# A change to a kernel

A Trainium2 kernel in raw Bass. Each change is traced through the code before it is run; then its result is given, and at the end why.

## The inputs

From the reference program:

~~~python
D_MODEL = 1024
BATCH = 1
SEQ = 1024
DEPTH = 1
N_META = 16
D_CONV = D_MODEL
CONV_WIDTH = 31
HG_HEADS = 8
HG_DK = 128
HG_DV = D_MODEL // HG_HEADS
D_HK = HG_HEADS * HG_DK
D_HV = HG_HEADS * HG_DV
CHUNK = 64
EPS = 1e-6
SPLIT_SIZES = (D_CONV, D_CONV, D_CONV, D_HK, D_HK, D_HV, D_HV, D_MODEL, D_MODEL)
D_IN = D_CONV * 3 + D_HK * 2 + D_HV * 2 + D_MODEL * 2
_first_inputs = first_inputs
_narrow_inputs = first_inputs
LEFT_CHUNKS = 8
BAND = (LEFT_CHUNKS + 1) * CHUNK
ATT_HEAD_DIM = 64
ATT_HEADS = D_MODEL // 128
ATT_WIDTH = ATT_HEADS * ATT_HEAD_DIM
REL_CLIP = 128
CONV_CH = D_MODEL // 4
CONV_K = 3
SG_WIDTH = D_MODEL // 4
SG_GROUPS = 4
SG_GROUP_DIM = SG_WIDTH // SG_GROUPS
SG_BLOCK = 128
GROUP_DIM = 64
MIX_WIDTH = ATT_WIDTH + CONV_CH + SG_WIDTH
N_GROUPS = MIX_WIDTH // GROUP_DIM
IN_WIDTH = 3 * ATT_WIDTH + 3 * CONV_CH + 2 * SG_WIDTH
D_FF = 4 * D_MODEL
_first_inputs_2 = second_inputs
_narrow_inputs_2 = second_inputs
D_MIX = D_MODEL
OFF_Q = 0
def setup_inputs(seed=0):
    out = dict(first_inputs(seed))
    for name, value in second_inputs(seed + 1).items():
        if name != "x":
            out[name + "_2"] = value
    for name, value in third_inputs(seed + 2).items():
        if name != "x":
            out[name + "_3"] = value
    return out
def setup_inputs(seed=0):
    import zlib
    import numpy as np
    out = dict(_drawn_inputs(seed))
    spreads = {}
    factors = {'rel_bias_2': 2.765}
    for name, (base, spread) in spreads.items():
        noise = np.random.default_rng([zlib.crc32(name.encode()), seed]).standard_normal(out[name].shape)
        drawn = base * np.exp(spread * noise) if base else spread * noise
        out[name] = __import__('jax').numpy.asarray(drawn.astype(out[name].dtype))
    for name, factor in factors.items():
        out[name] = (out[name] * factor).astype(out[name].dtype)
    return out
~~~

## The kernel

This version passes the check below. Parts that the changes do not touch are left out, as marked.

~~~python
from contextlib import ExitStack
import numpy as np
import concourse.bass as bass
from concourse import mybir
F = mybir.dt.float32
FR = mybir.dt.float32r
I32 = mybir.dt.int32
ACT = mybir.ActivationFunctionType
ALU = mybir.AluOpType
AX = mybir.AxisListType.X
ADD, SUB, MUL, MAX, MIN = ALU.add, ALU.subtract, ALU.mult, ALU.max, ALU.min
COPY, SQUARE, EXP, SQRT = ACT.Copy, ACT.Square, ACT.Exp, ACT.Sqrt
P = 128
D_MODEL = 1024
T = 1024
KT = 8
META = 16
TM = T + META
TAPS = 31
HIST = TAPS - 1
EPS = 1e-6
# ... lines 22 to 26 left out
BAND = 640
# ... lines 28 to 47 left out
SGU, QKV, SHORT, OUT2, MLP2 = 100, 108, 120, 126, 138
# ... lines 49 to 58 left out
def down_at(base, g, j, hf=0):
# ... lines 60 to 66 left out
POOL_ORDER = (0, 1, 2, 6, 7, 3, 4, 5)
# ... lines 68 to 72 left out
    def tick(self, *key, by=1):
        self.n += by
        assert not self.draft or key not in self.at, key
        self.at[key] = self.n
        return self.sem, by
    def __call__(self, *key):
        return self.sem, (self.at.get(key, 1) if self.draft else self.at[key])
class Transfers:
    def __init__(self, signals):
        self.signals, self.n = signals, 0
    def turn(self):
        s = self.signals[self.n % len(self.signals)]
        self.n += 1
        return s, (s.sem, s.n) if s.n else None
# ... lines 87 to 93 left out
        self.loaded, self.stored = self.loads.done, self.stores.done
        self.hi, self.lo = new("weight_hi"), new("weight_lo")
        self.gemm, self.h_used = new("product_done"), new("tile_used")
        self.h_hi, self.h_lo_v, self.h_lo_p = new("tile_hi"), new("tile_lo_dve"), new("tile_lo_pool")
        self.ev, self.ev_v = new("evacuated_act"), new("evacuated_dve")
        self.sq, self.acc_v, self.acc_p = new("squares"), new("sums_dve"), new("sums_pool")
        self.tok, self.root, self.inv = new("token_sums"), new("token_roots"), new("token_inverses")
        self.bc, self.row, self.nrm = new("rows_spread"), new("rows_kept"), new("normed")
# ... lines 102 to 107 left out
        self.gn_pe, self.gn_act, self.gn_dve = new("group_sums"), new("group_act"), new("group_dve")
        self.at_pe, self.at_act, self.at_dve = new("attention_products"), new("attention_act"), new("attention_dve")
        self.sc_dve = new("short_conv_dve")
# ... lines 111 to 114 left out
class Banks:
    def __init__(self, aps):
        self.aps, self.freed, self.n, self.at = list(aps), [None] * len(aps), 0, {}
    def take(self, key, until):
        s = self.n % len(self.aps)
        self.n += 1
        old, self.freed[s], self.at[key] = self.freed[s], until, self.aps[s]
        return self.aps[s], old
    def of(self, *key):
        return self.at[key]
    def only(self, *aps):
        self.aps, self.freed, self.n = list(aps), [None] * len(aps), 0
class Side:
    def __init__(self):
        self.jobs = []
    def turn(self, n=1):
        for _ in range(n):
            if self.jobs:
                try:
                    next(self.jobs[0])
                except StopIteration:
                    self.jobs.pop(0)
    def add(self, job):
        self.jobs.append(job)
        return job
    def finish(self, job):
        while job in self.jobs:
            self.turn()
# ... lines 143 to 145 left out
def pause(n):
    for _ in range(n):
        yield
# ... lines 149 to 154 left out
def flat(ap):
    return ap.rearrange("p a b -> p (a b)")
# ... lines 157 to 163 left out
def program(nc, A, tables, draft):
# ... lines 165 to 168 left out
    def sb(name, shape, dt=F, scope=ctx):
        return scope.enter_context(nc.sbuf_tensor(name, shape, dt))
# ... lines 171 to 173 left out
    hh = sb("hh", [P, KT, TM], FR)
    hl = sb("hl", [P, KT, TM], FR)
# ... lines 176 to 179 left out
    O = X = MX = Y = B0 = sb("B0", [P, KT, T])
    psum = ctx.enter_context(nc.psum_tensor("psum", [P, 8, 512], F))
# ... lines 182 to 202 left out
    with ExitStack() as s:
        Cb = sb("Cb", [P, KT, T], F, s)
        av = sb("av", [P, 2, HIST + T], F, s)
# ... lines 206 to 211 left out
    with ExitStack() as s:
        qa = sb("qa", [P, 2, T], F, s)
        ka = sb("ka", [P, 2, T], F, s)
        va = sb("va", [P, 2, T], F, s)
        oa = sb("oa", [P, 8, 128], F, s)
        bias = sb("bias", [P, 2, BAND], F, s)
# ... lines 218 to 225 stand in the diff
        sgw = sb("sgw", [P, 4, 128], F, s)
        sgc = sb("sgc", [P, 3, 256], F, s)
# ... lines 228 to 239 left out
    with ExitStack() as s:
# ... lines 241 to 245 left out
        row = sb("row", [4, 2, T], F, s)
# ... lines 247 to 270 left out
    def V(name, i=0, n=1):
        return vec[:, VECS[name][0] + i:VECS[name][0] + i + n]
# ... lines 273 to 275 left out
    ident, ones = C("ident"), C("ones")
    selA8 = C("selA8").rearrange("p (h m) -> p h m", h=8)
    selB8 = C("selB8", 8).rearrange("p (h m) -> p h m", h=8)
# ... lines 279 to 291 stand in the diff
    def spent(i):
        return c.gemm(i, 1 if i in DOWN else 0)
    def free_tile(ver, k):
        last = POOL_ORDER[-1] if ver == "cat" else KT - 1
# ... lines 296 to 298 left out
    def side_of(ap, hf):
        return ap[:, hf * 512:(hf + 1) * 512]
    def on_pool(ver, k):
        return k in GP_TILES and (ver, k) != ("mix", 5)
    def gn_sq(k):
# ... lines 304 to 313 stand in the diff
    def up_buf(tmp6, u):
# ... lines 315 to 328 left out
    def xr_of(m, *hf):
        if not hf:
            return av[:, m % 2, 0:T]
        n = m - 4 + 4 * hf[0]
        return av[:, n // 2 % 2, n % 2 * 512:n % 2 * 512 + 512]
    def square_of(m):
# ... lines 335 to 342 stand in the diff
    CAT_ORDER = (0, 1, 2, 6, 7, 5, 3, 4)
    POOLS = (3, 2, 1, 0)
    def mixed(k):
        return c.at_act("mx", k) if k < 4 else c.gn_dve("y", k - 4, 1)
    def tensor():
        pe = nc.tensor
        side = Side()
        def grab(ring, key, until):
            x, old = ring.take(key, until)
            if old:
                pe.wait_ge(*old)
            return x
        split_in = set()
        def three(pr, hd, i, k, kw, first, final, xh, xl, off, halves=(0, 1)):
            s = i % 2
            if (i, kw // 4) not in split_in:
                split_in.add((i, kw // 4))
                pe.wait_ge(*c.lo(i, kw // 4))
            a, b = wh[:, s, kw * 128:(kw + 1) * 128], wl[:, s, kw * 128:(kw + 1) * 128]
            if hd is not None:
                parts = [(pr[:, j, 0:REST], HEAD + j * REST, REST) for j in range(2)]
                lead = [(hd[:, 0:HEAD], 0, HEAD)]
                groups = [parts, lead] if first else [parts + lead]
            else:
                groups = [[(pr[:, j, :], off + j * 512, 512) for j in halves]]
            for g in groups:
                for n, (w, x) in enumerate(((a, xh), (b, xh), (a, xl))):
                    for out, c0, width in g:
                        ins = pe.matmul(out, w, x[:, k, c0:c0 + width], start=first and n == 0, stop=final and n == 2)
            return ins
        def gemm(i, until, lead=None, ready=None, last=False, order=tuple(range(KT))):
            pr = grab(pairs, (i, 0), until)
            hd = grab(head, (i,), lead) if lead else None
            for n, k in enumerate(order):
                if ready:
                    pe.wait_ge(*low_done(ready, k))
                ins = three(pr, hd, i, k, k, n == 0, n == KT - 1, hh, hl, META)
                if last and n < KT - 1:
                    ins.then_inc(*c.h_used.tick(i, k))
                if n < KT - 1:
                    side.turn()
            ins.then_inc(*c.gemm.tick(i, 0))
            side.turn()
        def gemm_half(i, hf, until, ver=None):
            pr = grab(pairs, (i, 0), until)
            for k in range(KT):
                if ver:
                    pe.wait_ge(*low_done(ver, k, hf))
                ins = three(pr, None, i, k, k, k == 0, k == KT - 1, hh, hl, META, (hf,))
                if k < KT - 1:
# ... lines 393 to 398 stand in the diff
                k = order[n]
                if n == 0:
                    prs[e] = grab(pairs, (i + e, 0), untils[e])
# ... lines 402 to 417 left out
        def spread(st, slot, meta=False):
# ... lines 419 to 524 left out
        job = None
# ... lines 526 to 564 left out
        job = None
# ... lines 566 to 615 left out
        for hf in range(2):
# ... lines 617 to 620 left out
        def group_norm(ks):
# ... lines 622 to 632 left out
            for k in ks:
                for g in range(2):
                    x = grab(aux, ("gb", k, g), c.gn_dve("y", k, g))
                    pe.wait_ge(*c.gn_dve("r", ks[0], g))
                    pe.matmul(x, selB4[:, k, :], R[:, g * 512:(g + 1) * 512],
                              start=True, stop=True).then_inc(*c.gn_pe.tick("row", k, g))
                yield
        def spatial():
# ... lines 641 to 650 left out
            for m in range(2):
                for g in range(2):
                    x = grab(aux, ("mix", m, g), c.sp_dve("add", m, g))
                    pe.wait_ge(*c.sp_dve("b", 7))
                    for b_ in range(4):
                        for n in range(2):
                            ins = pe.matmul(x[64 * n:64 * n + 64, b_ * 128:(b_ + 1) * 128],
                                            vg[:, 4 * g + b_, (2 * m + n) * 64:(2 * m + n + 1) * 64],
                                            sgw[:, 2 * m + n, :], start=True, stop=True)
                    ins.then_inc(*c.sp_pe.tick("mix", m, g))
                    yield
# ... lines 662 to 726 stand in the diff
            for n in range(4):
                until = c.ev("sv", n, hf) if n < 2 else c.ev("su", n - 2, hf)
                gemm_half(SGU + 4 * hf + n, hf, until, "nx2" if n == 0 else None)
            if hf == 0:
# ... lines 731 to 754 stand in the diff
        duo(OUT2, "mix", [c.ev_v("x2", 0), c.ev_v("x2", 1)], order=MIX_ORDER)
# ... lines 756 to 770 left out
        for hf in range(2):
# ... lines 772 to 816 left out
        for hf in range(2):
            last_downs(MLP2, hf, hdh, hdl)
            side.add(rest_square("n6", hf))
        for hf in range(2):
# ... lines 821 to 900 left out
        job = None
# ... lines 902 to 948 left out
        for hf in range(2):
# ... lines 950 to 976 left out
    def scalar():
        se = nc.scalar
        side = Side()
        done = [0]
        def split(n):
            while done[0] <= min(n, NSLAB - 1):
                i = done[0]
                done[0] += 1
                s = i % 2
                se.wait_ge(*c.weight_in[s](i))
                if i >= 2:
                    se.wait_ge(*spent(i - 2))
                se.activation(wh[:, s, :], raw[:, s, :], COPY).then_inc(*c.hi.tick(i))
        def slab(i):
            split(i + 1)
            side.turn(KT)
# ... lines 993 to 1010 left out
        def roots(st, slot, func, meta=False, **kw):
# ... lines 1012 to 1118 left out
        job = None
# ... lines 1120 to 1204 left out
        job = None
# ... lines 1206 to 1275 left out
        def squares_out(m, *hf):
            se.wait_ge(*c.ev_v("out", m, *hf))
            for n, (st, scale) in enumerate((("o1", 1.0), ("o2", V("final_g", m)))):
                dst, x = out_square(m, n), X[:, m, :]
                if m > 3:
                    se.wait_ge(*(c.acc_v(st, 4, *hf) if m == 7 else c.acc_v(st, m - 3)))
                    dst, x = side_of(dst, *hf), side_of(x, *hf)
                se.activation(dst, x, SQUARE, scale=scale).then_inc(*c.sq.tick(st, m, *hf))
        def roots_out(hf):
            ra, rb = (rr[:, z, 4 * hf:4 * hf + 4] for z in range(2))
            se.wait_ge(*c.tok("o", hf))
            se.activation(ra, aux.of("tok", "o", hf)[:, 0:4], SQRT, scale=1.0 / 1024,
                          bias=EPS).then_inc(*c.root.tick("o1", hf))
# ... lines 1289 to 1314 left out
        def group_norm(ks, ready, slot_free, rows_free):
            for n, k in enumerate(ks):
                se.wait_ge(*ready[n])
                se.wait_ge(*slot_free[n])
                se.activation(gn_sq(k), MX[:, 4 + k, :], SQUARE).then_inc(*c.gn_act.tick("sq", k))
                yield
            se.wait_ge(*c.gn_pe("sum", ks[-1]))
            if rows_free:
                se.wait_ge(*rows_free)
            for g in range(2):
                se.activation(group_rows(ks)[:, g * 512:(g + 1) * 512], aux.of("gs", ks[0], g)[0:8, :], SQRT,
                              scale=1.0 / 64, bias=EPS).then_inc(*c.gn_act.tick("root", ks[0], g))
            yield from pause(5 + len(ks))
        def spatial():
            for g in range(2):
                yield from pause(2 if g == 0 else 5)
                for m in range(2):
                    se.wait_ge(*c.sp_pe("t", m, g))
                    se.activation(vg[:, 4 * g:4 * g + 4, 128 * m:128 * (m + 1)], chunks(aux.of("sv", m, g), 4),
                                  COPY).then_inc(*c.sp_act.tick("t", m, g))
# ... lines 1335 to 1337 left out
            se.activation(bag[:, :, 1:2], bag[:, :, 1:2], SQRT, scale=1.0, bias=EPS).then_inc(*c.sp_act.tick("sd"))
            yield
            yield from pause(8 + 8 + 4)
            yield from group_norm([2, 3], [c.sp_dve("mul", 0, 1), c.sp_dve("mul", 1, 1)],
# ... lines 1342 to 1382 stand in the diff
            x = pairs.of(i, 0)[:, hf, :]
            if n < 2:
                se.activation(vg[:, 4 * hf:4 * hf + 4, 128 * m:128 * (m + 1)], chunks(x, 4),
                              ACT.Gelu).then_inc(*c.ev.tick("sv", m, hf))
            else:
                se.wait_ge(*c.stored("xs", 6 + m, hf))
                se.activation(side_of(MX[:, 6 + m, :], hf), x, ACT.Gelu).then_inc(*c.ev.tick("su", m, hf))
# ... lines 1390 to 1395 left out
        job = side.add(spatial())
        for n in range(4):
            slab(SGU + 4 + n)
            gates_in(n, 1)
        for j in range(4):
# ... lines 1401 to 1441 stand in the diff
        high("mix", 7, MX[:, 7, :], mixed(7))
        duo(OUT2)
        side.drain()
        def square(st, m, ready, *hf):
            se.wait_ge(*ready)
            dst, x = square_5(st, m), X[:, m, :]
# ... lines 1448 to 1451 left out
            if hf:
                dst, x = side_of(dst, *hf), side_of(x, *hf)
            se.activation(dst, x, SQUARE).then_inc(*c.sq.tick(st, m, *hf))
        def half_mean_root(st, hf):
            se.wait_ge(*c.tok(st, hf))
            se.activation(rr[:, 0, 4 * hf:4 * hf + 4], aux.of("tok", st, hf)[:, 0:4], SQRT, scale=1.0 / 1024,
                          bias=EPS).then_inc(*c.root.tick(st, hf))
        def mlp_high(k, hf):
            half_high("ff2", k, hf, half_slot(xn, k), c.nrm("ff2", k, hf))
        def relu_half(base, tmp6, u, hf):
            se.wait_ge(*c.gemm(base + 4 * hf + u, 0))
            if 4 * hf + u > 5:
                se.wait_ge(*c.ml_dve("lo", base, u - 2, 0))
            se.activation(up_half(tmp6, u, hf), pairs.of(base + 4 * hf + u, 0)[:, hf, :],
                          ACT.Relu).then_inc(*c.ev.tick("up", base, u, hf))
        def first_ups(base, tmp6, xh, high):
            def up_high(u, hf):
                se.wait_ge(*c.ml_dve("sq", base, u, hf))
# ... lines 1470 to 1530 left out
        for hf, tiles in ((0, ((), (), (), ())), (1, ((), (0, 1), (2, 3, 4), (5, 6)))):
# ... lines 1532 to 1624 left out
        job = side.add(mlstm(0))
# ... lines 1626 to 1752 left out
    def vector():
        ve = nc.vector
        side = Side()
# ... lines 1756 to 1766 left out
        def inverse(st, slot, meta=False):
# ... lines 1768 to 1797 left out
        ve.tensor_tensor(lbv[:, 0, :], lbv[:, 1, :], lbv[:, 2, :], ADD).then_inc(*c.small.tick("sum"))
# ... lines 1799 to 1847 left out
                        ve.tensor_tensor(dst, src, m, MUL).then_inc(*c.hg_dve.tick("A", h, lv, g))
# ... lines 1849 to 1903 left out
        job = None
# ... lines 1905 to 1942 left out
            def add(k):
                ve.wait_ge(*c.sq("cs", k))
                if k > 1:
                    ve.wait_ge(*c.acc_v("cs", k - 1))
                ve.tensor_tensor(accc[:, :], accc[:, :], tmp[:, (23 + k) % 3, :], ADD).then_inc(*c.acc_v.tick("cs", k))
# ... lines 1948 to 1979 left out
        job = None
# ... lines 1981 to 2124 left out
                    ve.scalar_tensor_tensor(y, y, V("gg2", 4 + k), aux.of("gb", k, g), MUL,
                                            MUL).then_inc(*c.gn_dve.tick("y", k, g))
                yield
        def spatial():
# ... lines 2129 to 2137 left out
            ve.reciprocal(bag[:, :, 1:2], bag[:, :, 1:2]).then_inc(*c.sp_dve.tick("inv"))
            yield
            ve.wait_ge(*c.sp_dve("inv"))
            ve.wait_ge(*c.loaded("sgc"))
            for i in range(8):
# ... lines 2143 to 2145 left out
                ve.tensor_tensor(vg[:, i, :], vg[:, i, :], sgc[:, 0, :], MUL).then_inc(*c.sp_dve.tick("g", i))
                ve.wait_ge(*c.sp_dve("g", i))
                ve.tensor_tensor(vg[:, i, :], vg[:, i, :], sgc[:, 1, :], ADD).then_inc(*c.sp_dve.tick("b", i))
                yield
            yield from pause(8)
            for m in range(2):
                for g in range(2):
# ... lines 2153 to 2156 left out
                    ve.tensor_tensor(chunks(u, 4), chunks(aux.of("mix", m, g), 4),
                                     sgc[:, 2:3, m * 128:(m + 1) * 128].to_broadcast([P, 4, 128]),
                                     ADD).then_inc(*c.sp_dve.tick("add", m, g))
                    ve.wait_ge(*c.ev("su", m, g))
                    ve.wait_ge(*c.sp_dve("add", m, g))
# ... lines 2162 to 2211 stand in the diff
                         C("tri").rearrange("p (o t) -> p o t", o=1).to_broadcast([P, 4, 128]),
                         MUL).then_inc(*c.sp_dve.tick("ws"))
        ve.memset(zb[:, 0:2], 0.0).then_inc(*c.sp_dve.tick("pad"))
# ... lines 2215 to 2221 stand in the diff
            yield from group_norm([m])
        for m in range(2):
# ... lines 2224 to 2232 stand in the diff
            for n in (1, 2):
                ve.wait_ge(*c.sc_dve("tap", m, n - 1))
                key = ("tap", m, 1) if n == 1 else ("c", m)
# ... lines 2236 to 2242 stand in the diff
                    low("mix", k, MX[:, k, :])
            ve.wait_ge(*c.ev("bg", m))
            ve.wait_ge(*c.sc_dve("c", m))
            ve.tensor_tensor(y, y, gt[:, 0, :], MUL).then_inc(*c.sc_dve.tick("y", m))
# ... lines 2247 to 2252 left out
        def mixed_in(m, *hf):
            i, x, b = OUT2 + m + (4 * hf[0] if hf else 0), X[:, m, :], xb_of(m)
            ve.wait_ge(*c.gemm(i, 0))
            ve.wait_ge(*c.loaded("xb", m))
# ... lines 2257 to 2260 left out
        def add_mean_square(st, m, *hf):
            acc, y = acc5[:, :], square_5(st, m)
            ve.wait_ge(*c.sq(st, m, *hf))
# ... lines 2264 to 2311 left out
            ve.tensor_tensor(q, q, q, MUL).then_inc(*c.ml_dve.tick("sq", base, u, *hf))
            ve.wait_ge(*c.ml_act("hi", base, u, *hf))
            ve.tensor_tensor(xl, q, fp(xh), SUB).then_inc(*c.ml_dve.tick("lo", base, u, *hf))
# ... lines 2315 to 2344 left out
        for hf, tiles in ((0, {}), (1, {2: (0, 1), 3: (2,), 4: (3, 4), 5: (5,), 6: (6, 7)})):
# ... lines 2346 to 2399 left out
            ve.tensor_scalar(i_, i_, -1.0, None, MUL).then_inc(*c.gt_dve.tick("nm"))
# ... lines 2401 to 2507 left out
        job = None
# ... lines 2509 to 2531 left out
                ve.tensor_tensor(q[:, w:], src[:, w:], src[:, 0:T - w], ADD).then_inc(*c.pl_dve.tick("sum", g, t))
# ... lines 2533 to 2678 left out
            ve.tensor_tensor(x, x, aux.of("row", "m2", hf), SUB).then_inc(*c.nrm.tick("m2", k, hf))
# ... lines 2680 to 2753 left out
        side = Side()
        done = [0]
        def split(n):
            while done[0] <= min(n, NSLAB - 1):
                i = done[0]
                done[0] += 1
                s = i % 2
                gp.wait_ge(*c.hi(i))
                for p in range(2):
                    a = slice(p * 512, (p + 1) * 512)
                    gp.tensor_tensor(wl[:, s, a], raw[:, s, a], fp(wh[:, s, a]), SUB).then_inc(*c.lo.tick(i, p))
        def slab(i):
            split(i + 1)
            side.turn(KT)
# ... lines 2768 to 2822 left out
        job = None
# ... lines 2824 to 2840 left out
        job = None
# ... lines 2842 to 2917 left out
    def sync():
        sp = nc.sync
        side = Side()
# ... lines 2921 to 2928 left out
        def load(key, out, in_):
            s, before = c.loads.turn()
            if before:
                sp.wait_ge(*before)
            sp.dma_start(out, in_).then_inc(*s.tick(*key, by=16))
# ... lines 2934 to 2938 left out
        def slab(i, last=False):
            fetch(i + 2)
            side.turn(KT - 1)
            if last:
                fetch(i + 3)
            side.turn()
# ... lines 2945 to 2989 left out
        def branch(base, name, source, freed):
            load((name, 0), av[:, 0, 0:T], source(0))
            duo(base)
            for m in range(8):
                if m < 7:
                    sp.wait_ge(*freed(m - 1))
# ... lines 2996 to 3014 left out
        for n, (m, hf) in enumerate(tiles):
# ... lines 3016 to 3021 left out
        def keep(*ks):
# ... lines 3023 to 3037 stand in the diff
        load(("sgw",), flat(sgw[:, :, :]), A["sgw"])
        load(("sgc",), flat(sgc[:, :, :]), A["sgc"])
        fetch(SGU + 7)
        keep_half(6, 1)
        keep_half(7, 1)
# ... lines 3043 to 3055 stand in the diff
        sp.wait_ge(*c.stored("xs", 0))
        load(("xb", 0), xs0[:, :], XS[0])
# ... lines 3058 to 3081 left out
        for hf in range(2):
# ... lines 3083 to 3194 left out
    bias = I["rel_bias_2"][0][:, rel]
# ... lines 3196 to 3212 left out
_INS = ("xin", "wts", "vec", "cst", "masks", "bias", "sgw", "sgc", "w_pool")
# ... lines 3214 to 3221 left out
        A = {n: nc.dram_tensor("in_" + n, arrays["in_" + n].shape, F, kind="ExternalInput").ap() for n in _INS}
# ... lines 3223 to 3227 left out
~~~

## The check

Each version is built for the chip and then run in the instruction-level simulator with its race detector on. The run must end, and the outputs must be finite and agree with the reference within bounds. A version can fail by a data race, a semaphore race, a deadlock, NaN or inf, wrong values, a read of memory that it has not written, or a refusal by the build. The simulator fills memory that was never written with NaN and refuses most reads of bytes that still belong to an earlier tile.

## Change 1, to the kernel above

~~~diff
--- before.py
+++ after.py
@@ -218,8 +218,8 @@
         pp = sb("pp", [P, 3, BAND], F, s)
         pt = sb("pt", [P, 2, BAND], F, s)
         st2 = sb("st2", [P, 4, 8], F, s)
-        ss2 = sb("ss2", [P, 8], F, s)
-        rsum = sb("rsum", [P, 2, 8], F, s)
+        ss2 = sb("ss2", [P, 16], F, s)
+        rsum = sb("rsum", [P, 16], F, s)
         zb = sb("zb", [P, T + 2], F, s)
         gt = sb("gt", [P, 2, T], F, s)
         vg = sb("vg", [P, 8, 256], F, s)
@@ -279,13 +279,15 @@
     selA4 = C("selA4").rearrange("p (t m) -> p t m", t=4)
     selB4 = C("selB4", 8).rearrange("p (t m) -> p t m", t=4)
     pairs = Banks([psum[:, 0:2, :], psum[:, 2:4, :]])
+    lanes = Banks([psum[:, 2, :], psum[:, 3, :]])
     head = Banks([psum[:, 4, :]])
     aux = Banks([psum[:, 5, :], psum[:, 6, :], psum[:, 7, :]])
-    S, TL, PT, OUT = psum[:, 4:6, :], psum[:, 5, 128:256], psum[:, 6, :], psum[:, 7, :]
+    S = [flat(psum[:, 4 * hd:4 * hd + 2, :]) for hd in range(2)]
+    OUT = S[0][:, 640:768]
+    PT = [flat(psum[:, 6:8, :])[:, 0:640], flat(psum[:, 6:8, :])[:, 640:1024], S[1][:, 640:896]]
     LB, OML = lbv[:, 1, :], lbv[:, 2, :]
     i_, f_, a_, u_, w_ = row[:, 0, :], row[:, 1, :], pb[0:4, 0, :], pb[0:4, 1, :], h3[0:4, :]
     shf = kd3[0:4, :]
-    osq = vg[:, :, 0:64]
     decay = work[:, 4, :]
     def lev(lv):
         return work[:, lv % 4, 0:T]
@@ -304,10 +306,9 @@
         return gt[:, 0 if k == 2 else 1, :]
     def group_rows(ks):
         return zb[0:8, 2:] if 2 in ks else qa[0:8, 0, :]
-    def pp_slot(j, n):
-        return pp[:, (16 * j + n) % 3, :]
-    def pt_slot(j, n):
-        return pt[:, (16 * j + n) % 2, :]
+    def pp_slot(n, hd):
+        z = 2 * (n % 2) + hd
+        return pp[:, z, :] if z < 3 else flat(vg[:, :, :])[:, 0:BAND]
     def gate_buf(m):
         return (sg[:, 1, 0:T], sg[:, 1, 0:T], sg[:, 1, 0:T], sg[:, 1, 0:T], av[:, 0, 0:T], av[:, 1, 0:T],
                 sg[:, 1, 0:T], av[:, 0, 0:T])[m]
@@ -335,8 +336,10 @@
         return t7[:, (0, 0, 1, 3, 4, 5, 0, 1)[m], :] if m else acc7[:, :]
     sums = t7[:, 2, :]
     def keys(i):
-        n = min(BAND, 128 * (i % 8 + 1))
-        return n, 128 * (i % 8 + 1) - n
+        n = min(BAND, 128 * (i + 1))
+        return n, 128 * (i + 1) - n
+    def turned(n, hd):
+        return min(384, keys(n)[0]) if hd else keys(n)[0]
     taps = flat(psum[:, 6:8, :])
     KEEP_X = (6, 7, 4, 5, 0, 1, 2, 3)
     MIX_ORDER = (0, 1, 2, 3, 4, 6, 7, 5)
@@ -393,6 +396,15 @@
                     side.turn()
             ins.then_inc(*c.gemm.tick(i, 0))
             side.turn()
+        def gemm_halves(i, untils):
+            for hf in range(2):
+                grab(lanes, (i, hf), untils[hf])
+                for k in range(KT):
+                    ins = three(psum[:, 2:4, :], None, i, k, k, k == 0, k == KT - 1, hh, hl, META, (hf,))
+                    if k < KT - 1:
+                        side.turn()
+                ins.then_inc(*(c.gemm.tick(i, 0) if hf else c.gemm.tick(i, "left")))
+                side.turn()
         def duo(i, ver, untils, lead=None, order=tuple(range(KT))):
             prs, hds = [None, None], [None, None]
             for e, n in duo_steps():
@@ -662,65 +674,59 @@
             yield from group_norm([2, 3])
         def attention(j):
             s = j % 2
-            sp = flat(S)
-            if j:
-                pe.wait_ge(*c.at_act("mx", j - 1))
             pe.wait_ge(*c.ev("av", j))
             for n in range(8):
-                ins = pe.transpose(sp[:, n * 128:(n + 1) * 128], va[:, s, n * 128:(n + 1) * 128], ident)
+                ins = pe.transpose(S[1][:, n * 128:(n + 1) * 128], va[:, s, n * 128:(n + 1) * 128], ident)
             ins.then_inc(*c.at_pe.tick("vT", j))
             yield
-            for n in range(18):
-                if n < 16:
-                    hd, i = n // 8, n % 8
+            for n in range(10):
+                if n < 8:
                     nk, k0 = keys(n)
-                    lo = 64 * hd
                     if n == 0:
                         pe.wait_ge(*c.at_act("vT", j))
+                        if j:
+                            pe.wait_ge(*c.at_act("mx", j - 1))
                     else:
-                        pe.wait_ge(*c.at_dve("max", j, n - 1))
-                    if nk > 512 and n >= 2 and keys(n - 2)[0] > 512:
-                        pe.wait_ge(*c.at_act("tail", j, n - 2))
-                    for a0 in range(0, nk, 512):
-                        wd = min(512, nk - a0)
-                        ins = pe.matmul(sp[:, a0:a0 + wd], qa[lo:lo + 64, s, i * 128:(i + 1) * 128],
-                                        ka[lo:lo + 64, s, k0 + a0:k0 + a0 + wd], start=True, stop=True)
+                        pe.wait_ge(*c.at_dve("max", j, n - 1, 1))
+                    for a0 in range(0, nk, 256):
+                        wd = min(256, nk - a0)
+                        for hd in range(2):
+                            lo = 64 * hd
+                            ins = pe.matmul(S[hd][:, a0:a0 + wd], qa[lo:lo + 64, s, n * 128:(n + 1) * 128],
+                                            ka[lo:lo + 64, s, k0 + a0:k0 + a0 + wd], start=True, stop=True)
                     ins.then_inc(*c.at_pe.tick("qk", j, n))
-                if n >= 2:
-                    m = n - 2
-                    hd, i = m // 8, m % 8
-                    nk = min(BAND, 128 * (i + 1))
-                    kt = i + 1 - nk // 128
-                    pe.wait_ge(*c.at_act("pT", j, m))
-                    if m == 0 and j:
-                        pe.wait_ge(*c.at_dve("o", j - 1, 1))
-                    if m == 8:
-                        pe.wait_ge(*c.at_dve("o", j, 0))
-                    for b_ in range(nk // 128):
-                        a0 = (kt + b_) * 128 + 64 * hd
-                        ins = pe.matmul(OUT[:, 64 * i:64 * i + 64], pt_slot(j, m)[:, b_ * 128:(b_ + 1) * 128],
-                                        va[:, s, a0:a0 + 64], start=(b_ == 0), stop=(b_ == nk // 128 - 1))
-                    ins.then_inc(*c.at_pe.tick("pv", j, m))
-                if 1 <= n < 17:
+                yield
+                for hd in range(2):
+                    if n >= 2:
+                        m = n - 2
+                        nk, k0 = keys(m)
+                        pe.wait_ge(*c.at_act("pT", j, m, hd))
+                        if hd == 0 and m:
+                            pe.wait_ge(*c.at_dve("o", j, m - 1))
+                        if hd and nk > 384:
+                            pe.wait_ge(*c.at_dve("pT", j, m))
+                        for b_ in range(nk // 128):
+                            a0 = k0 + b_ * 128 + 64 * hd
+                            ins = pe.matmul(OUT[:, 64 * hd:64 * hd + 64], pt[:, hd, b_ * 128:(b_ + 1) * 128],
+                                            va[:, s, a0:a0 + 64], start=(b_ == 0), stop=(b_ == nk // 128 - 1))
+                        if hd:
+                            ins.then_inc(*c.at_pe.tick("pv", j, m))
+                    yield
+                if 1 <= n < 9:
                     m = n - 1
-                    nk = min(BAND, 128 * (m % 8 + 1))
-                    p = pp_slot(j, m)
-                    pe.wait_ge(*c.at_act("exp", j, m))
-                    if nk > 512:
-                        pe.transpose(TL, p[:, 512:640], ident).then_inc(*c.at_pe.tick("tail", j, m))
-                    if m:
-                        pe.wait_ge(*c.at_act("pT", j, m - 1))
-                    elif j:
-                        pe.wait_ge(*c.at_act("pT", j - 1, 15))
-                    for b_ in range(min(512, nk) // 128):
-                        ins = pe.transpose(PT[:, b_ * 128:(b_ + 1) * 128], p[:, b_ * 128:(b_ + 1) * 128], ident)
-                    ins.then_inc(*c.at_pe.tick("pT", j, m))
+                    nk = keys(m)[0]
+                    for hd in range(2):
+                        pe.wait_ge(*c.at_act("exp", j, m, hd))
+                        for b_ in range(nk // 128):
+                            x, z = (PT[2], b_ - 3) if hd and b_ > 2 else (PT[hd], b_)
+                            ins = pe.transpose(x[:, z * 128:(z + 1) * 128],
+                                               pp_slot(m, hd)[:, b_ * 128:(b_ + 1) * 128], ident)
+                        ins.then_inc(*c.at_pe.tick("pT", j, m, hd))
                 yield
-            yield
-            yield
-            pe.wait_ge(*c.at_dve("tn", j, 1))
+            yield from pause(4)
+            pe.wait_ge(*c.at_dve("tn", j))
             for i in range(8):
-                ins = pe.transpose(sp[:, i * 128:(i + 1) * 128], oa[:, i, :], ident)
+                ins = pe.transpose(S[0][:, i * 128:(i + 1) * 128], oa[:, i, :], ident)
             ins.then_inc(*c.at_pe.tick("mx", j))
         job = None
         for hf in range(2):
@@ -731,24 +737,34 @@
                 side.drain()
                 job = side.add(spatial())
         for j in range(4):
-            gemm(QKV + 3 * j, c.ev("aq", j))
-            gemm(QKV + 3 * j + 1, c.ev("ak", j))
-            gemm(QKV + 3 * j + 2, c.ev("av", j))
+            for n, name in enumerate(("aq", "ak", "av")):
+                if j:
+                    gemm_halves(QKV + 3 * j + n, [c.ev(name, j, 0), c.ev(name, j)])
+                else:
+                    gemm(QKV + n, c.ev(name, 0))
             side.finish(job)
             if j == 0:
                 for point in aux.freed:
                     pe.wait_ge(*point)
+                lanes.freed = [c.ev("ak", 0), c.ev("ak", 0)]
+                assert pairs.n % 2 == 1
             job = side.add(attention(j))
         def tile_norm(m):
             pe.wait_ge(*c.at_act("mx", 3))
             yield from group_norm([m])
         for m in range(2):
             i = SHORT + 3 * m
-            gemm(i, c.ev("cg", m))
-            gemm(i + 1, c.ev_v("xh", m))
-            gemm(i + 2, c.ev("bg", m), last=(m == 1))
+            gemm_halves(i, [c.ev("cg", m, 0), c.ev("cg", m)])
             if m == 0:
+                gemm_halves(i + 1, [c.ev_v("xh", m, 0), c.ev_v("xh", m)])
+                gemm_halves(i + 2, [c.ev("bg", m, 0), c.ev("bg", m)])
+                side.finish(job)
                 side.add(tile_norm(0))
+            else:
+                pairs.only(psum[:, 0:2, :], psum[:, 2:4, :])
+                pairs.freed = [c.at_act("mx", 3), c.ev("cg", 1)]
+                gemm(i + 1, c.ev_v("xh", m))
+                gemm(i + 2, c.ev("bg", m), last=True)
         side.drain()
         side.add(pause(1))
         side.add(tile_norm(1))
@@ -1342,41 +1358,38 @@
                                   [c.sp_dve("mul", 1, 0), c.sp_dve("mul", 1, 1)], None)
         def attention(j):
             s = j % 2
-            sp = flat(S)
             se.wait_ge(*c.at_pe("vT", j))
-            se.activation(va[:, s, :], sp, COPY).then_inc(*c.at_act.tick("vT", j))
-            yield
-            for n in range(18):
-                if 1 <= n < 17:
-                    m = n - 1
-                    nk, _ = keys(m)
-                    q = pt_slot(j, m)
-                    if m >= 2:
-                        se.wait_ge(*c.at_pe("pv", j, m - 2))
-                    elif j:
-                        se.wait_ge(*c.at_pe("pv", j - 1, 14 + m))
-                    if nk > 512:
-                        se.wait_ge(*c.at_pe("tail", j, m))
-                        se.activation(q[:, 512:640], TL, COPY).then_inc(*c.at_act.tick("tail", j, m))
-                    se.wait_ge(*c.at_pe("pT", j, m))
-                    w3 = min(512, nk)
-                    se.activation(q[:, 0:w3], PT[:, 0:w3], COPY).then_inc(*c.at_act.tick("pT", j, m))
-                if n < 16:
-                    nk, _ = keys(n)
-                    p = pp_slot(j, n)
-                    se.wait_ge(*c.at_dve("nm", j, n))
-                    se.activation(p[:, 0:nk], p[:, 0:nk], EXP, bias=st2[:, n % 4, 1:2],
-                                  accum_out=rsum[:, n // 8, n % 8:n % 8 + 1]).then_inc(*c.at_act.tick("exp", j, n))
-                if n in (9, 17):
-                    hd = n // 16
-                    se.wait_ge(*c.at_dve("ss", j, hd))
-                    se.activation(ss2[:, :], ss2[:, :], SQRT, scale=1.0 / 64, bias=EPS).then_inc(*c.at_act.tick("ss", j, hd))
+            se.activation(va[:, s, :], S[1], COPY).then_inc(*c.at_act.tick("vT", j))
+            yield
+            for n in range(10):
                 yield
-            yield
-            yield
+                for hd in range(2):
+                    if n < 8:
+                        p = pp_slot(n, hd)[:, 0:keys(n)[0]]
+                        se.wait_ge(*c.at_dve("nm", j, n, hd))
+                        se.activation(p, p, EXP, bias=st2[:, 2 * (n % 2) + hd, 1:2],
+                                      accum_out=rsum[:, 2 * n + hd:2 * n + hd + 1]).then_inc(*c.at_act.tick("exp", j, n, hd))
+                    yield
+                if 1 <= n < 9:
+                    for hd in range(2):
+                        w = turned(n - 1, hd)
+                        se.wait_ge(*c.at_pe("pT", j, n - 1, hd))
+                        se.activation(pt[:, hd, 0:w], PT[hd][:, 0:w], COPY).then_inc(*c.at_act.tick("pT", j, n - 1, hd))
+                yield
+            se.wait_ge(*c.at_dve("s", j))
+            se.activation(ss2[:, :], ss2[:, :], SQRT, scale=1.0 / 64).then_inc(*c.at_act.tick("ss", j))
+            yield from pause(4)
             se.wait_ge(*c.at_pe("mx", j))
             se.wait_ge(*c.stored("xs", j))
-            se.activation(MX[:, j, :], sp, COPY, scale=V("gg2", j)).then_inc(*c.at_act.tick("mx", j))
+            se.activation(MX[:, j, :], S[0], COPY, scale=V("gg2", j)).then_inc(*c.at_act.tick("mx", j))
+        def slab_halves(i, evict):
+            split(i + 1)
+            side.turn(9)
+            se.wait_ge(*c.gemm(i, "left"))
+            evict(0)
+            side.turn(7)
+            se.wait_ge(*c.gemm(i, 0))
+            evict(1)
         def gates_in(n, hf):
             i, m = SGU + 4 * hf + n, n % 2
             se.wait_ge(*c.gemm(i, 0))
@@ -1401,41 +1414,50 @@
             s = j % 2
             for n, (name, dst, scale) in enumerate((("aq", qa, 0.125), ("ak", ka, 1.0), ("av", va, 1.0))):
                 i = QKV + 3 * j + n
-                slab(i)
-                se.wait_ge(*c.gemm(i, 0))
-                if j >= 2 and n == 0:
-                    se.wait_ge(*c.at_pe("pv", j - 2, 15))
-                se.activation(dst[:, s, :], flat(pairs.of(i, 0)), COPY, scale=scale).then_inc(*c.ev.tick(name, j))
+                def evict(hf):
+                    if j >= 2 and n == 0 and hf == 0:
+                        se.wait_ge(*c.at_pe("pv", j - 2, 7))
+                    se.activation(side_of(dst[:, s, :], hf), lanes.of(i, hf), COPY,
+                                  scale=scale).then_inc(*(c.ev.tick(name, j) if hf else c.ev.tick(name, j, 0)))
+                if j:
+                    slab_halves(i, evict)
+                else:
+                    slab(i)
+                    se.wait_ge(*c.gemm(i, 0))
+                    se.activation(dst[:, s, :], flat(pairs.of(i, 0)), COPY, scale=scale).then_inc(*c.ev.tick(name, j))
             side.finish(job)
             job = side.add(attention(j))
         def tile_norm(m):
             yield from group_norm([m], [c.sc_dve("y", m)], [c.gn_pe("sum", 3 if m == 0 else 0)],
-                                  c.at_pe("pv", 2, 15) if m == 0 else c.gn_pe("row", 0, 1))
+                                  c.at_pe("pv", 2, 7) if m == 0 else c.gn_pe("row", 0, 1))
             if m == 1:
                 high("mix", 5, MX[:, 5, :], mixed(5))
         for m in range(2):
             i = SHORT + 3 * m
-            slab(i)
-            se.wait_ge(*c.gemm(i, 0))
+            def evict_cg(hf):
+                if hf == 0:
+                    se.wait_ge(*(c.sc_dve("c", 0) if m else c.gn_pe("row", 3, 1)))
+                se.activation(zb[:, 2 + 512 * hf:514 + 512 * hf], lanes.of(i, hf),
+                              COPY).then_inc(*(c.ev.tick("cg", m) if hf else c.ev.tick("cg", m, 0)))
+            def evict_bg(hf):
+                if hf == 0:
+                    se.wait_ge(*c.gn_pe("sum", 2))
+                se.activation(side_of(gt[:, 0, :], hf), lanes.of(i + 2, hf),
+                              COPY).then_inc(*(c.ev.tick("bg", 0) if hf else c.ev.tick("bg", 0, 0)))
+            slab_halves(i, evict_cg)
             if m == 0:
-                se.wait_ge(*c.gn_pe("row", 3, 1))
+                split(i + 2)
+                side.turn(16)
+                slab_halves(i + 2, evict_bg)
+                side.finish(job)
+                side.add(tile_norm(0))
             else:
-                se.wait_ge(*c.sc_dve("c", 0))
-            se.activation(zb[:, 2:], flat(pairs.of(i, 0)), COPY).then_inc(*c.ev.tick("cg", m))
-            slab(i + 1)
-            if m == 0:
-                slab(i + 2)
-            else:
+                slab(i + 1)
                 side.drain()
                 last_slab(i + 2, "mix", {k: (MX[:, k, :], mixed(k)) for k in (0, 1, 2, 3, 4, 6)})
-            se.wait_ge(*c.gemm(i + 2, 0))
-            if m == 0:
-                se.wait_ge(*c.gn_pe("sum", 2))
-            else:
+                se.wait_ge(*c.gemm(i + 2, 0))
                 se.wait_ge(*c.sc_dve("y", 0))
-            se.activation(gt[:, 0, :], flat(pairs.of(i + 2, 0)), COPY).then_inc(*c.ev.tick("bg", m))
-            if m == 0:
-                side.add(tile_norm(0))
+                se.activation(gt[:, 0, :], flat(pairs.of(i + 2, 0)), COPY).then_inc(*c.ev.tick("bg", m))
         split(OUT2 + 1)
         side.add(tile_norm(1))
         side.turn()
@@ -2162,50 +2184,56 @@
                     ve.tensor_tensor(y, y, u, MUL).then_inc(*c.sp_dve.tick("mul", m, g))
                     yield
             yield from group_norm([2, 3])
-        def wide(ap):
-            return ap.rearrange("p (t o) -> p t o", o=1).to_broadcast([P, 8, 64])
+        def heads_of(ap):
+            return ap.rearrange("p t (h d) -> p (t h) d", h=2)
         def attention(j):
-            sp = flat(S)
-            yield
-            for n in range(18):
-                m = n - 2
-                if n < 16:
-                    nk, _ = keys(n)
-                    hd = n // 8
-                    mx, nm = (st2[:, n % 4, z:z + 1] for z in range(2))
-                    if n % 8 == 0:
-                        ve.wait_ge(*c.loaded("bias", 2 * j + hd))
-                    if n >= 3:
-                        ve.wait_ge(*c.at_pe("pT", j, n - 3))
-                    elif j:
-                        ve.wait_ge(*c.at_pe("pT", j - 1, 13 + n))
-                    ve.wait_ge(*c.at_pe("qk", j, n))
-                    if nk > 512 and n and keys(n - 1)[0] > 512:
-                        ve.wait_ge(*c.at_act("tail", j, n - 1))
-                    ve.tensor_tensor_reduce(pp_slot(j, n)[:, 0:nk], sp[:, 0:nk], bias[:, hd, BAND - nk:BAND], 1.0,
-                                            -3.0e38, ADD, MAX, mx).then_inc(*c.at_dve.tick("max", j, n))
-                    ve.wait_ge(*c.at_dve("max", j, n))
-                    ve.tensor_scalar(nm, mx, -1.0, None, MUL).then_inc(*c.at_dve.tick("nm", j, n))
-                if m in (7, 15):
-                    hd = m // 8
-                    oh = oa[:, :, 64 * hd:64 * hd + 64]
-                    ve.wait_ge(*c.at_act("exp", j, m))
-                    ve.reciprocal(rsum[:, hd, :], rsum[:, hd, :]).then_inc(*c.at_dve.tick("r", j, hd))
+            yield
+            for n in range(10):
+                if n < 8:
+                    nk = keys(n)[0]
+                    for hd in range(2):
+                        slot = 2 * (n % 2) + hd
+                        mx, nm = (st2[:, slot, z:z + 1] for z in range(2))
+                        if n == 0:
+                            ve.wait_ge(*c.loaded("bias", 2 * j + hd))
+                        if n >= 2:
+                            ve.wait_ge(*c.at_pe("pT", j, n - 2, hd))
+                        elif j:
+                            ve.wait_ge(*c.at_pe("pT", j - 1, 6 + n, hd))
+                        ve.wait_ge(*c.at_pe("qk", j, n))
+                        ve.tensor_tensor_reduce(pp_slot(n, hd)[:, 0:nk], S[hd][:, 0:nk], bias[:, hd, BAND - nk:BAND],
+                                                1.0, -3.0e38, ADD, MAX, mx).then_inc(*c.at_dve.tick("max", j, n, hd))
+                        ve.wait_ge(*c.at_dve("max", j, n, hd))
+                        ve.tensor_scalar(nm, mx, -1.0, None, MUL).then_inc(*c.at_dve.tick("nm", j, n, hd))
+                yield
+                yield
+                if n >= 2:
+                    m = n - 2
                     ve.wait_ge(*c.at_pe("pv", j, m))
-                    if j and hd == 0:
+                    if j and m == 0:
                         ve.wait_ge(*c.at_pe("mx", j - 1))
-                    ve.wait_ge(*c.at_dve("r", j, hd))
-                    ve.tensor_tensor(oh, OUT.rearrange("p (t c) -> p t c", t=8), wide(rsum[:, hd, :]),
-                                     MUL).then_inc(*c.at_dve.tick("o", j, hd))
-                    ve.wait_ge(*c.at_dve("o", j, hd))
-                    ve.tensor_tensor(osq, oh, oh, MUL).then_inc(*c.at_dve.tick("sq", j, hd))
-                    ve.wait_ge(*c.at_dve("sq", j, hd))
-                    ve.tensor_reduce(ss2[:, :], osq, AX, ADD).then_inc(*c.at_dve.tick("ss", j, hd))
-                    ve.wait_ge(*c.at_act("ss", j, hd))
-                    ve.reciprocal(ss2[:, :], ss2[:, :]).then_inc(*c.at_dve.tick("ri", j, hd))
-                    ve.wait_ge(*c.at_dve("ri", j, hd))
-                    ve.tensor_tensor(oh, oh, wide(ss2[:, :]), MUL).then_inc(*c.at_dve.tick("tn", j, hd))
+                    ve.tensor_copy(oa[:, m, :], OUT).then_inc(*c.at_dve.tick("o", j, m))
+                    ve.wait_ge(*c.at_dve("o", j, m))
+                    for hd in range(2):
+                        x, z = oa[:, m, 64 * hd:64 * hd + 64], 2 * m + hd
+                        ve.tensor_tensor_reduce(flat(vg[:, 4:8, :])[:, 64 * z:64 * z + 64], x, x, 1.0, 0.0, MUL, ADD,
+                                                ss2[:, z:z + 1]).then_inc(*c.at_dve.tick("ss", j, z))
                 yield
+                if 1 <= n < 9 and keys(n - 1)[0] > 384:
+                    nk = keys(n - 1)[0]
+                    ve.wait_ge(*c.at_pe("pT", j, n - 1, 1))
+                    ve.tensor_copy(pt[:, 1, 384:nk], PT[2][:, 0:nk - 384]).then_inc(*c.at_dve.tick("pT", j, n - 1))
+                yield
+            ve.wait_ge(*c.at_act("exp", j, 7, 1))
+            ve.tensor_tensor(rsum[:, :], rsum[:, :], rsum[:, :], MUL).then_inc(*c.at_dve.tick("r", j))
+            ve.wait_ge(*c.at_dve("r", j))
+            ve.scalar_tensor_tensor(ss2[:, :], rsum[:, :], 64.0 * EPS, ss2[:, :], MUL, ADD).then_inc(*c.at_dve.tick("s", j))
+            ve.wait_ge(*c.at_act("ss", j))
+            ve.reciprocal(ss2[:, :], ss2[:, :]).then_inc(*c.at_dve.tick("ri", j))
+            ve.wait_ge(*c.at_dve("ri", j))
+            ve.tensor_tensor(heads_of(oa[:, :, :]), heads_of(oa[:, :, :]),
+                             ss2[:, :].rearrange("p (t o) -> p t o", o=1).to_broadcast([P, 16, 64]),
+                             MUL).then_inc(*c.at_dve.tick("tn", j))
             yield
         ve.wait_ge(*c.loaded("sgw"))
         ve.tensor_tensor(sgw[:, :, :], sgw[:, :, :],
@@ -2215,7 +2243,7 @@
         job = side.add(spatial())
         side.turn(32)
         for j in range(4):
-            side.turn(24)
+            side.turn(48 if j else 24)
             side.finish(job)
             job = side.add(attention(j))
         def tile_norm(m):
@@ -2224,9 +2252,18 @@
             i = SHORT + 3 * m
             y = MX[:, 4 + m, :]
             side.turn(16)
-            ve.wait_ge(*c.gemm(i + 1, 0))
             ve.wait_ge(*c.ev("cg", m))
-            ve.tensor_tensor(zb[:, 2:], zb[:, 2:], flat(pairs.of(i + 1, 0)), MUL).then_inc(*c.ev_v.tick("xh", m))
+            if m == 0:
+                for hf in range(2):
+                    side.turn(7 if hf else 9)
+                    z = zb[:, 2 + 512 * hf:514 + 512 * hf]
+                    ve.wait_ge(*(c.gemm(i + 1, 0) if hf else c.gemm(i + 1, "left")))
+                    ve.tensor_tensor(z, z, lanes.of(i + 1, hf),
+                                     MUL).then_inc(*(c.ev_v.tick("xh", 0) if hf else c.ev_v.tick("xh", 0, 0)))
+            else:
+                side.turn(8)
+                ve.wait_ge(*c.gemm(i + 1, 0))
+                ve.tensor_tensor(zb[:, 2:], zb[:, 2:], flat(pairs.of(i + 1, 0)), MUL).then_inc(*c.ev_v.tick("xh", m))
             ve.wait_ge(*c.ev_v("xh", m))
             ve.wait_ge(*c.stored("xs", 4 + m))
             ve.tensor_scalar(y, zb[:, 0:T], V("cw2", m), None, MUL).then_inc(*c.sc_dve.tick("tap", m, 0))
@@ -2236,7 +2273,8 @@
                 ve.scalar_tensor_tensor(y, zb[:, n:n + T], V("cw2", 2 * n + m), y, MUL,
                                         ADD).then_inc(*c.sc_dve.tick(*key))
             if m == 0:
-                side.turn(8)
+                side.turn(16)
+                side.finish(job)
             else:
                 side.drain()
                 for k in (0, 1, 2, 4):
@@ -3023,15 +3061,11 @@
             for k in ks:
                 sp.wait_ge(*c.nrm("x1", k, 1))
                 store(("xs", k), XS[k], X[:, k, :])
-        def attention(j):
-            yield
-            for n in range(18):
-                if n in (0, 8):
-                    if j:
-                        sp.wait_ge(*c.at_dve("max", j - 1, n + 7))
-                    load(("bias", 2 * j + n // 8), bias[:, n // 8, :], A["bias"][2 * j + n // 8])
-                yield
-            yield
+        def biases(j):
+            for hd in range(2):
+                if j:
+                    sp.wait_ge(*c.at_dve("max", j - 1, 7, hd))
+                load(("bias", 2 * j + hd), bias[:, hd, :], A["bias"][2 * j + hd])
         fetch(SGU + 3)
         keep_half(6, 0)
         keep_half(7, 0)
@@ -3043,13 +3077,11 @@
         for n, ks in enumerate((KEEP_X[2:4], KEEP_X[4:6], KEEP_X[6:8])):
             fetch(QKV + n)
             keep(*ks)
-        job = None
         for j in range(4):
-            for n in range(3):
-                slab(QKV + 3 * j + n)
-            if job:
-                side.finish(job)
-            job = side.add(attention(j))
+            slab(QKV + 3 * j)
+            slab(QKV + 3 * j + 1)
+            biases(j)
+            slab(QKV + 3 * j + 2)
         for i in range(SHORT, SHORT + 6):
             slab(i, last=(i == SHORT + 5))
         side.drain()
~~~

### Trace

1. Hunks in order.
- `ss2`, `rsum` become [P,16].
- `lanes` = banks 2, 3. `S[0]` = banks 0-1, `S[1]` = banks 4-5. `OUT` = bank 1 columns 128:256. `PT[0]` = bank 6 plus bank 7 columns 0:128. `PT[1]` = bank 7 columns 128:512. `PT[2]` = bank 5 columns 128:384. `osq` is removed.
- `pp_slot(n, hd)`: three `pp` slots, and a fourth at flat `vg` 0:640.
- `keys` loses `% 8`; `turned` is added.
- `gemm_halves` on the lanes, with a new key `"left"`.
- PE attention: both heads per step, 10 steps.
- PE QKV and short-conv loops use lanes; `pairs` is reset at m=1.
- ACT attention and `slab_halves`; ACT evictions by half.
- DVE attention: per-block copy and squares, then one normalisation at the end.
- DVE turn counts and `xh` halves.
- SP: `biases(j)`, issued before the third slab.

2. Ordering rule. The Trainium skill, "PSUM — Partial Sum Buffer", states that ScalarE and VectorE queues are strict FIFO and that matmuls complete in program order. Each signal counts, so a wait on a later tick covers the earlier ticks of that engine.

3. `qk` writes by two row tiles. hd=0 uses partitions 0:64 and writes banks 0-1; hd=1 uses 64:128 and writes banks 4-5. Different row tiles never share a bank. With nk=640 the pieces are 0:256, 256:512 and 512:640, each inside one bank. Sizes: n=0..3 give 128..512, n=4..7 give 640 with k0=0,128,256,384.

4. Bank 1 holds head 0's score tail (columns 0:128) and `OUT`.
- Does `qk` n collide with DVE's copy of `OUT`? In step n-1, PE's `pv` for m=n-3 waits on `o` n-4 only. `qk` n waits on `max` (n-1, 1).
- DVE order in step n-1: `max` n-1, then `o` n-3. So `max` n-1 does not cover `o` n-3.
- Is there another cover? PE step n-1 after `pv`: the transposes of m=n-2 wait on `exp` (n-2, hd), which follows `nm` n-2 in DVE step n-2. That is earlier still.
- With real numbers, n=5: PE step 4 issues `qk` 4, `pv` 2, `pT` 3. DVE step 4 issues `max` (4,0), `max` (4,1), then waits on `pv` 2 and runs `ve.tensor_copy(oa[:, m, :], OUT)` for m=2, reading bank 1.
- PE step 5: `pe.wait_ge(*c.at_dve("max", j, n - 1, 1))` = `max` (4,1), then it writes `S[0][:, 512:640]`, bank 1, all 128 output partitions.
- The tick `o` 2 comes after `max` (4,1) on `at_dve`. PE first waits on `o` 2 at `if hd == 0 and m: ... ("o", j, m - 1)` for m=3, which stands after `qk` 5 in step 5.
- The first such case is n=4: `qk` 4 (nk=640) waits on `max` (3,1), while `o` 1 is read in DVE step 3 after that tick.

5. Could a PE wait in step 3 order `o` 1 before `qk` 4? Step 3's waits: `max` (2,1); ACT `pT` (1, hd); DVE `o` 0; DVE `pT` only when nk>384 (m=1 has 256, so none); ACT `exp` (2, hd).
- ACT `pT` 1 waits only on PE. `exp` 2 waits on `nm` 2, in DVE step 2, before `o` 0.
- None reaches `o` 1. The matmul into bank 1 columns 0:128 and the VectorE read of bank 1 columns 128:256 are unordered. The same skill page states that a different address in one bank × quadrant still collides.

6. Bank 1, the other direction: `pv` m=n-2 writes `OUT` right after `qk` n, while DVE `max` (n,0) reads `S[0][:, 0:nk]`.
- For n=4, `pv` 2 waits on ACT `pT` (2,0) and DVE `o` 1. DVE issues `o` 1 in step 3, before `max` (4,0).
- For hd=1, `if hd and nk > 384` waits on DVE `pT` m, issued in step m+1 = n-1, also earlier.
- ACT `pT` 2 sits in ACT step 3 after `exp` 3, so it reaches `nm` 3 only.
- So `pv` 2 writes bank 1 while `max` (4,0) reads bank 1 columns 0:128. Both start on completion of `qk` 4: DVE by its wait, PE by program order. They overlap in time as well as in ordering.

7. Bank 7. PE transposes head 0 (bank 6, and bank 7 for b_=4), ticks `pT` (m,0), then writes `PT[1]` in bank 7 after `exp` (m,1).
- ACT copies `PT[0][:, 0:w]` after waiting on `pT` (m,0) only.
- For m=4, w=640, so ACT reads bank 7 columns 0:128 while PE writes columns 128:512.
- `exp` (4,1) was issued by ACT in step 4, before this copy in step 5, so it orders nothing here. This is a third unordered pair, one step later.

8. Overwrite of `PT` bytes. The old wait on `pT` m-1 is gone. PE step n runs `pv` n-2 first, which waits on ACT `pT` (n-2, hd) for both heads, and these precede the transposes of n-1. At n=1 the previous head pair's `pv` 7 did the same. That wait closes it. For `PT[2]`, DVE `pT` m-1 is waited on in `pv` hd=1, and `exp` (m,1) covers `max` m. But `max` (m+1, 1) reads bank 5 columns 0:128 in DVE step m+1 while PE writes `PT[2]` in its step m+1 for m=3: no wait links them, so bank 5 has a fourth pair.

9. `pt` overwrite. ACT `pT` (m, hd) waits on PE `pT` m, which follows `pv` m-1 on the same counter. Covered, and likewise for DVE's copy into `pt[:, 1, 384:nk]`.

10. `ss2`. `ss` ticks run up to z=15; then `r`, `ve.wait_ge(r)`, then `s` reads `ss2`. `r` is a later tick on `at_dve`, so under FIFO completion the wait covers `ss` 15. The squares scratch is flat `vg` 1024:2048, apart from slot 3 at 0:640.

11. Arithmetic. o/sqrt((Σo² + 64·EPS·r²)/64) = (o/r)/sqrt(mean((o/r)²) + EPS), which equals the old form. All 16 `rsum` and `ss2` columns are written before use.

12. Lanes and j=0. Bank 4 `vT` follows the waits on `aux.freed`; `head` is freed in lines left out. `av` 0 must sit in banks 0-1: `pairs.n % 2 == 1` after the third gemm means slot 0, and the count before it is left out. `vT` waits on `ev("av", 0)` before `qk` writes `S[0]`. `vT` j+1 into `S[1]` follows `mx` j on PE, which waited on `tn` j, later than all DVE reads of bank 5.

13. Deadlock check. The k-th turn pairs across engines. PE `mx` comes after 1+40+4 yields and needs `tn`; DVE needs ACT `ss`, issued after ACT's 41 yields, so both are earlier. SP `biases(j)` waits on `max` (j-1, 7); `slab` fetches two ahead, so no weight needed by then is held. No cycle shows.

14. Weighing. No build refusal or cycle appears in the printed lines. The unordered pairs of steps 4-8 touch disjoint columns of one bank, and exist on every schedule from j=0, n=4. The change packs banks 1, 5 and 7 this way on purpose, yet drops the old `tail` waits that kept such accesses apart; the Trainium skill does not say at what granularity the simulator's detector checks PSUM. Byte-level ordering holds everywhere traced, so a pass remains possible. The forecast is a PSUM bank conflict in bank 1, first `qk` 4 against `o` 1 or `pv` 2 against `max` (4,0).

Verdict before the run: it fails with a data race (chance of passing: 36 in 100).

### Result

The version failed with a data race.

~~~text
PsumBankConflict: PSUM bank conflict (core 0): PE WRITE(psum) and the earlier DVE READ(psum) both use PSUM bank 1, partitions 0-31, and nothing orders them: the earlier instruction is DVE instruction #880 and engine PE is only synchronized with DVE instructions through #878.
Prior Instruction I-23556 : DVE TensorCopy wait:S[attention_products]>=11 out=[dt.float32@oa_set+128:[[1024, 128], [1, 128]]] in=[dt.float32@psum_set+640:[[4096, 128], [1, 128]]]  update:S[attention_dve]++1
Current Instruction I-7552 :  PE Matmult out=[dt.float32@psum_set+512:[[4096, 128], [1, 128]]] in=[dt.float32@ka_set+512:[[2048, 64], [1, 128]], dt.float32@qa_set+512:[[2048, 64], [1, 128]]] start_tensor_calc=True stop_tensor_calc=True tile_size=(64, 128) tile_position=(0, 0) 
~~~

## Trying a fix

Step 4 found this: the DVE copy into `oa_set+128` is `o` 1 (`attention_products` at least 11), and the PE write at `psum_set+512` is `qk` 4. A repair orders that pair, steps 6-8's pairs, and `qk` n after DVE `pT` n-2 in bank 5.

~~~diff
--- before.py
+++ after.py
@@ -689,4 +689,6 @@
                     else:
                         pe.wait_ge(*c.at_dve("max", j, n - 1, 1))
+                    if n > 3:
+                        pe.wait_ge(*(c.at_dve("o", j, 1) if n == 4 else c.at_dve("pT", j, n - 2)))
                     for a0 in range(0, nk, 256):
                         wd = min(256, nk - a0)
@@ -697,4 +699,6 @@
                     ins.then_inc(*c.at_pe.tick("qk", j, n))
                 yield
+                if 4 <= n < 8:
+                    pe.wait_ge(*c.at_dve("max", j, n, 1))
                 for hd in range(2):
                     if n >= 2:
@@ -1374,5 +1378,5 @@
                     for hd in range(2):
                         w = turned(n - 1, hd)
-                        se.wait_ge(*c.at_pe("pT", j, n - 1, hd))
+                        se.wait_ge(*c.at_pe("pT", j, n - 1, hd if w <= 512 else 1))
                         se.activation(pt[:, hd, 0:w], PT[hd][:, 0:w], COPY).then_inc(*c.at_act.tick("pT", j, n - 1, hd))
                 yield
~~~

`qk` 4 now follows `o` 1, and later `qk` n follow DVE `pT` n-2, hence `o` n-3 too. `pv` and the transposes follow `max` (n, 1), and ACT reads bank 7 after head 1's transposes. Each added wait names work of the same or an earlier turn, so no cycle appears. The remaining risk is a second fault that the first one hid, in the short convolution's handover or in lines left out. Chance of passing: 80 in 100.

The patched version passed the check.

The run confirms that the added waits are accepted and end without deadlock or conflict; the patched version was not run on a chip. The patch cures the fault and keeps the packed banks. Its wait on `max` (n, 1) is coarser than head 0's `pv` needs: `max` (n, 0) would order bank 1. It gives up overlap of `pv` with head 1's `max`, and of ACT's head 0 copy with head 1's transposes. No hunk was tested alone.

## Why change 1 failed

The rule comes from the Trainium skill, "PSUM — Partial Sum Buffer": two engines on one bank × quadrant at the same time collide even at disjoint columns. On a chip, an overlap in time raises `PSUM_COLLISION` and corrupts the read (not run).

The kernel before the change had the same kind of `max` wait before `qk`, but `OUT` owned bank 7, so that wait did not have to cover the read of `OUT`.

The trace in hindsight. The forecast was right. Steps 4 and 5 decided it, and they hold. Step 6 overstates one thing: `pv` 2 does not start on completion of `qk` 4 alone, since it also waits on ACT `pT` (2,0), which follows `exp` (3,1), and on `o` 1; the pair is still unordered. The trace also missed a pair in bank 5: `qk` 5 writes head 1's tail after waiting on `max` (4,1) only, while DVE copies `PT[2]` for m=3 out of that bank later in its step 4. The patched version orders it.

Step 14 hedged on the detector's granularity; the message settles it, since it reports a conflict between disjoint columns. The pairs of steps 6, 7 and 8 hold by the code but were not reported: the first run stopped before them, and the patched version orders them. Step 6's "overlap in time" was not shown by a run. Step 12 rested on left-out lines for `head` and the `pairs` count, and said so.

To carry over. When a change packs a second buffer into the spare columns of a PSUM bank, list every engine's access to that bank per loop trip. Check that any two accesses by different engines to the same bank × quadrant, whatever their columns and reads against reads included, are ordered one way or the other, by a wait or by a chain of waits.
